# A change to a kernel

A Trainium2 kernel in raw Bass. Each change is traced through the code before it is run; then its result is given, and at the end why.

## The inputs

From the reference program:

~~~python
D_MODEL = 1024
BATCH = 1
SEQ = 256
DEPTH = 4
N_MIXERS = 3
GRID_W = 64
D_FF = 2816
NORM_EPS = 1e-6
HG_HEADS = 8
HG_DK = D_MODEL // HG_HEADS
HG_DV = D_MODEL // HG_HEADS
HG_CHUNK = 16
NA_HEADS = 16
NA_HEAD_DIM = D_MODEL // NA_HEADS
NA_WIN_R = 8
NA_WIN_C = 16
MLA_HEADS = 16
MLA_Q_LORA = 768
MLA_KV_LORA = 256
MLA_NOPE = 64
MLA_ROPE = 32
MLA_V = 64
ROPE_THETA = 10000.0
Q_BLOCK = 128
N_A = (DEPTH + 2) // 3
N_B = (DEPTH + 1) // 3
N_C = DEPTH // 3
NEG_INF = -1e30
DEPTH_2 = 2
HEAD_DIM = 64
CONV_CH = 256
CONV_K = 31
SC_CH = 256
SC_K = 3
SWA_Q_HEADS = 4
SWA_KV_HEADS = 2
WINDOW = 128
BLOCK = 128
FOX_HEADS = 4
N_BUCKETS = 32
MAX_DISTANCE = 128
N_BRANCH = 4
EPS = 1e-6
NEG_INF_2 = -1e30
SWA_COLS = (SWA_Q_HEADS + 2 * SWA_KV_HEADS) * HEAD_DIM
FOX_COLS = 3 * FOX_HEADS * HEAD_DIM + FOX_HEADS
SPLITS = tuple(int(s) for s in np.cumsum(_SIZES)[:-1])
IN_COLS = int(sum(_SIZES))
_drawn_inputs = setup_inputs
def setup_inputs(seed=0):
    out = dict(first_inputs(seed))
    for name, value in second_inputs(seed + 1).items():
        if name != "x":
            out[name + "_2"] = value
    return out
def setup_inputs(seed=0):
    import zlib
    import numpy as np
    out = dict(_drawn_inputs(seed))
    spreads = {}
    factors = {'na_q_norm': 8.0,
     'na_k_norm': 8.0,
     'mla_q_a_norm': 8.0,
     'mla_kv_a_norm': 8.0,
     'mla_q_norm': 8.0,
     'mla_k_norm': 8.0,
     'conf_dw_b_2': 4.549,
     'conf_ln_g_2': 45.752,
     'conf_ln_b_2': 113.125,
     'swa_q_norm_2': 50.442,
     'swa_k_norm_2': 56.626,
     'swa_sink_2': 200.0,
     'fox_q_norm_2': 54.164,
     'fox_k_norm_2': 58.955,
     'ffn2_norm_2': 12.257,
     'rel_bias_2': 49.096,
     'ffn1_norm_2': 8.0,
     'b_forget_2': 28.056,
     'mix_norm_2': 2.68}
    for name, (base, spread) in spreads.items():
        noise = np.random.default_rng([zlib.crc32(name.encode()), seed]).standard_normal(out[name].shape)
        drawn = base * np.exp(spread * noise) if base else spread * noise
        out[name] = __import__('jax').numpy.asarray(drawn.astype(out[name].dtype))
    for name, factor in factors.items():
        out[name] = (out[name] * factor).astype(out[name].dtype)
    return out
~~~

## The kernel

This version passes the check below. Parts that the changes do not touch are left out, as marked.

~~~python
from contextlib import ExitStack
import numpy as np
import concourse.bass as bass
from concourse import mybir
F32 = mybir.dt.float32
F32R = mybir.dt.float32r
BF16 = mybir.dt.bfloat16
U8 = mybir.dt.uint8
ACT = mybir.ActivationFunctionType
ALU = mybir.AluOpType
AX_X = mybir.AxisListType.X
P = 128
T = 256
# ... lines 14 to 21 left out
LOW = 3
# ... lines 23 to 25 left out
SLAB = TILES * P
NEG = -1e30
HG_HEADS = 8
HG_LAYERS = (0, 3)
HALVES = (1, 2, 4, 8, 16, 32, 64)
GROUP = HG_HEADS // 2
TREE_STEPS = ([("own", 0)] + [(n, 0) for n in range(7)] + [("own", 1), ("across", 0)] + [(n, 1) for n in range(6)]
# ... lines 33 to 36 left out
NA_HEADS = 16
NA_DIM = 64
# ... lines 39 to 41 left out
MLA_HEADS = 16
MLA_Q = 768
MLA_KV = 256
NOPE = 64
ROPE = 32
# ... lines 47 to 56 left out
MIXERS = ["hg", "na", "mla", "hg", "branches", "branches"]
def plan():
    at, out = 0, []
    for kind in MIXERS:
# ... lines 61 to 63 left out
        at = ffn2 + FFN_SLABS
# ... lines 65 to 67 left out
PARAMS = {}
def _params():
    at = 0
# ... lines 71 to 82 left out
N_PARAMS = _params()
CONSTS = {}
# ... lines 85 to 91 stand in the diff
        at += width
    return at
N_CONSTS = _consts()
# ... lines 95 to 98 left out
    def up(self, sem, n=1):
        self[sem] = self.get(sem, 0) + n
        return self[sem]
    def now(self, sem):
        return self.get(sem, 0)
def build(nc, W, PRM, CST, START, RPB, XIN, OUT, TOE_ROWS, TOE):
    ctx = ExitStack()
    with ctx:
        def sb(name, shape, dt=F32):
            return ctx.enter_context(nc.sbuf_tensor(name, shape, dt))
        def sem(name):
            return ctx.enter_context(nc.semaphore(name))
# ... lines 111 to 115 left out
        cst = sb("cst", [P, N_CONSTS])
# ... lines 117 to 119 left out
        gs = sb("gs", [P, 2, T])
        sg = sb("sg", [P, 2, T])
        ends = sb("ends", [P, 2 * KC, T], F32R)
# ... lines 123 to 125 left out
        rstd = sb("rstd", [P, T])
        rstdT = sb("rstdT", [P, TT])
# ... lines 128 to 133 stand in the diff
        oml = sb("oml", [P, 2, HG_HEADS])
        noml = sb("noml", [P, 2, HG_HEADS])
        lbt = sb("lbt", [P, 6 * HG_HEADS])
        zero16 = sb("zero16", [1, 4 * P], BF16)
        small = sb("small", [P, 8, 8])
        work = sb("work", [P, 10 * KC * T])
        acc = [ctx.enter_context(nc.psum_tensor(f"acc{i}", [P, 2, T], F32)) for i in range(4)]
        wide = ctx.enter_context(nc.psum_tensor("wide", [P, 4, 2, T], F32))
# ... lines 142 to 173 left out
        evac = sem("evac")
# ... lines 175 to 178 left out
        root_ready = sem("root_ready")
        spread_done = sem("spread_done")
# ... lines 181 to 183 left out
        guess_ready = sem("guess_ready")
# ... lines 185 to 211 left out
        def par(name, i=0, n=1, p=P):
            a, _ = PARAMS[name]
            return prm[0:p, a + i:a + i + n]
        def con(name, i=0, n=None, p=P):
            a, w = CONSTS[name]
            return cst[0:p, a + i:a + i + (w if n is None else n)]
        ident = con("ident")
        ones = con("ones")
        def region(at, n=1):
# ... lines 221 to 225 left out
        def backwards(ap):
            dims = [list(d) for d in ap.ap]
            step, n = dims[-1]
# ... lines 229 to 235 left out
        def halves(ap):
            return ap.rearrange("p a (b t) -> p (a b) t", b=2)
        def half64(h):
            return slice(64 * (h % 2), 64 * (h % 2) + 64)
# ... lines 240 to 249 left out
        hg_o, hg_sq = act3(0), act3(3)
# ... lines 251 to 255 left out
        squares_at = {"na": [bits(8, 2), bits(8, 3)], "branches": [bits(3, 0), bits(3, 1)]}
# ... lines 257 to 262 left out
        ml_krr, ml_sqr, ml_krot = act3(4)[:, 0, :], act3(4)[:, 1:5, :], act3(4)[:, 5, :]
        ml_rkv, ml_rq = act3(4)[:, 6, :], act3(4)[:, 7, :]
        ml_sqk, ml_qg = act3(0)[:, 0, :], act3(1)[:, 0:4, :]
        ml_v = region(6).rearrange("p (a n) -> p a n", a=TT)
        ml_sqn = act3(7)
# ... lines 268 to 287 left out
        def _(sp):
            half = SLAB // 2
# ... lines 290 to 305 left out
            sp.dma_start(raw[:, 0, 0:half], W[0][:, 0:half]).then_inc(first_half, 16)
            sp.dma_start(raw[:, 0, half:SLAB], W[0][:, half:SLAB]).then_inc(slab_loaded[0], 16)
            sp.dma_start(raw[:, 1, :], W[1]).then_inc(slab_loaded[1], 16)
            sp.dma_start(cst[:, :], CST).then_inc(consts_loaded, 16)
# ... lines 310 to 332 left out
        def _(pe):
# ... lines 334 to 347 left out
            def bank():
                n = n_prod[0]
                n_prod[0] += 1
                if n >= 2:
                    pe.wait_ge(evac, n - 1)
                return prod[n % 2]
# ... lines 354 to 392 left out
            def project(s, rhs=operand, **kw):
                slab_in(s)
                chunks(bank(), s, rhs, **kw).then_inc(slab_done, 1)
# ... lines 396 to 491 left out
            def attention(kind, heads, scores, values):
# ... lines 493 to 496 left out
                def step(i, between=None):
# ... lines 498 to 532 left out
            def hg(s):
# ... lines 534 to 537 left out
                def sums(name):
                    n = TREE_STEP[name]
                    if n >= 2:
                        kind, g = TREE_STEPS[n - 2]
                        if (kind, g) in COPIES:
                            pe.wait_ge(copied, b_copied + COPIES[kind, g])
                        elif kind == "out":
                            pe.wait_ge(mix_taken, b_out + g + 1)
                        else:
                            pe.wait_ge(tree_taken, b_taken + 7 * g + kind + 1)
# ... lines 548 to 552 left out
                def own_tokens(g):
                    pe.wait_ge(tree_ready, b_grown + GROWN["own", g])
# ... lines 555 to 559 left out
                def level(n, g):
                    half = HALVES[n]
# ... lines 562 to 592 left out
                def output_sums(g):
                    b = stat_bank()
# ... lines 595 to 610 stand in the diff
                    project(s + 6 + n)
                    level(n, 0)
                token_columns()
                out = [bank() for _ in range(TT)]
# ... lines 615 to 631 left out
                q0 = output_sums(0)
# ... lines 633 to 635 left out
                q1 = output_sums(1)
                output_spread(q0)
                output_spread(q1)
# ... lines 639 to 643 left out
                for j in range(1, 4):
                    project(s + 20 + j, mixed)
# ... lines 646 to 666 stand in the diff
                q, b = n_stat[0] % 2, stat_bank()
                for j in range(2, 5):
# ... lines 669 to 686 left out
                step = attention("na", NA_HEADS,
# ... lines 688 to 692 left out
                step(0)
                step(1)
                value_part(out, s + 11, 1)
                for i in range(2, NA_HEADS // 2 + 3):
                    step(i)
                pe.wait_ge(ot_ready, ot_base + NA_HEADS // 2)
# ... lines 699 to 707 stand in the diff
                c.up(mix_ready, 9 + 2)
                c.up(norm_ready, 1 + 4 + 2 + 2)
                def up(s):
                    project(s, mixed, k_chunks=6)
                def keys_and_values(s):
                    slab_in(s)
                    for u in range(2):
                        chunks(bank(), s, lambda k: mixed(6 + k), k_chunks=2, first=8 * u).then_inc(mid_done, 1)
# ... lines 716 to 721 left out
                def rotate(mixed_by_now, sources):
                    pe.wait_ge(mix_ready, mixes + mixed_by_now)
                    b = bank()
                    for i, src in enumerate(sources):
                        last = nc.tensor.matmul(b[:, i, :], con("rot"), src, start=True, stop=True)
                    last.then_inc(rot_done, 1)
# ... lines 728 to 748 stand in the diff
                project(s + 2)
                pe.wait_ge(sq_ready, c.up(sq_ready))
                stats([(ones, ml_sq[:, 6 + i, :]) for i in range(2)])
# ... lines 752 to 754 left out
                stats([(ones, ml_sq[:, i, :]) for i in range(MLA_Q // P)])
# ... lines 756 to 765 left out
                qk = key_sums()
                up(s + 8)
                q0, b = n_stat[0] % 2, stat_bank()
                query_sums(0, b, 0)
# ... lines 770 to 776 stand in the diff
                    pe.wait_ge(norm_ready, norms + 1 + g + 1)
                    spread_ropes(qk, g, [(i, acc[g][:, i, :]) for i in range(2)])
# ... lines 779 to 781 left out
                q1, b = n_stat[0] % 2, stat_bank()
                query_sums(1, b, 0)
                rotate(11, [ml_qg[:, 2 + i, :] for i in range(2)])
                pe.wait_ge(root_ready, c.up(root_ready))
                ropes = bank()
# ... lines 787 to 793 stand in the diff
                pe.wait_ge(evac, roped)
                step = attention("mla", MLA_HEADS,
                                 lambda h, tt: [(ml_qn[half64(h), h // 2, tt * P:(tt + 1) * P], ml_kn[half64(h), h // 2, :]),
                                                (ml_qr[part32(h), h // 4, tt * P:(tt + 1) * P], ml_kr[part32(h), h // 4, :])],
                                 lambda h, kt: ml_v[:, kt, h * 64:(h + 1) * 64])
                def second_half():
                    pe.wait_ge(root_ready, c.up(root_ready))
                    b = bank()
# ... lines 802 to 808 stand in the diff
                step(1)
                step(2)
                pe.wait_ge(var_ready, n_stat[0])
                step(3, second_half)
                for i in range(4, MLA_HEADS // 2 + 3):
                    step(i)
# ... lines 815 to 933 left out
        def _(act):
# ... lines 935 to 941 left out
            def root(width, rows=P):
                tables("natural_log_exp_and_others")
                q = n_stat[0] % 2
                n_stat[0] += 1
                act.wait_ge(var_ready, c.up(var_ready))
                nc.scalar.activation(guess[0:rows, q, 0:width], var[0:rows, q, 0:width], ACT.Ln).then_inc(act_step, 1)
                act.wait_ge(act_step, c.up(act_step))
                nc.scalar.activation(guess[0:rows, q, 0:width], guess[0:rows, q, 0:width], ACT.Exp, scale=-0.5).then_inc(guess_ready, 1)
# ... lines 950 to 967 left out
            def complete(gain, signal, s=None):
                for j in range(4):
                    act.wait_ge(signal, c.up(signal))
# ... lines 971 to 1016 left out
            def attention(heads, kind):
# ... lines 1018 to 1020 left out
                def step(i):
# ... lines 1022 to 1037 left out
            def hg(s, which, gain):
# ... lines 1039 to 1101 left out
                    ahead(s + 13 + n)
                    sigmoid(sg[:, :, :], gs[:, :, :])
# ... lines 1104 to 1112 stand in the diff
                complete(gain, evac, s + 20)
            def head_square(kind, j, src, taken=None):
# ... lines 1115 to 1117 left out
                square(squares_at[kind][j % 2], src)
            def na(s, gain):
                root(T)
                base = c.now(sq_taken)
                taken = {2: base + 1, 3: base + 2, 4: base + 3, 6: base + 4, 7: base + 5}
                for j in range(8):
# ... lines 1124 to 1134 stand in the diff
                step = attention(NA_HEADS, "na")
                step(0)
                step(1)
                ahead(s + 11)
                for i in range(2, NA_HEADS // 2 + 3):
                    step(i)
                complete(gain, evac, s + 12)
            def mla(s, gain):
# ... lines 1143 to 1164 left out
                evacuated_square(ml_sqk, ml_krr)
                for j in range(2):
                    for u in range(2):
                        m = 2 * j + u
                        evacuated_square(ml_sqn[:, 2 * m:2 * m + 2, :], ml_kn[:, 2 * m:2 * m + 2, :])
                        c.up(evac)
                    ahead(s + 5 + j)
                    if j == 0:
# ... lines 1173 to 1179 stand in the diff
                evacuated_square(ml_sqn[:, 2:4, :], ml_qn[:, 2:4, :])
# ... lines 1181 to 1187 stand in the diff
                evacuated_square(ml_sqn[:, 6:8, :], ml_qn[:, 6:8, :])
                ahead(s + 12)
# ... lines 1190 to 1196 stand in the diff
            def branches(s, gain, l):
                act.wait_ge(toe_kept, 16)
                act.dma_start(toe, TOE).then_inc(toe_loaded, 16)
                root(T)
                base = c.now(sq_taken)
                for j in range(4):
                    src = (br_q[:, 0:2, :], br_k[:, 0:2, :], br_q[:, 2:4, :], br_k[:, 2:4, :])[j]
                    ahead(s + j)
# ... lines 1205 to 1211 stand in the diff
                act.wait_ge(act_step, c.up(act_step))
                nc.scalar.activation(br_l, br_l, ACT.Ln, bias=con("ones", 0, 1, FOX_HEADS)).then_inc(log_ready, 1)
# ... lines 1214 to 1232 left out
                def turned(i):
                    for u in range(2):
                        act.wait_ge(t_done, c.up(t_done))
                        nc.scalar.activation(probsT[u], acc[2 * (i % 2) + u][:, :, :], ACT.Copy).then_inc(pt_ready, 1)
# ... lines 1237 to 1304 left out
            half = SLAB // 2
            act.wait_ge(first_half, 16)
            nc.scalar.activation(high[:, 0, 0:half], raw[:, 0, 0:half], ACT.Copy).then_inc(first_high, 1)
            act.wait_ge(slab_loaded[0], 16)
            nc.scalar.activation(high[:, 0, half:SLAB], raw[:, 0, half:SLAB], ACT.Copy).then_inc(high_ready, 1)
# ... lines 1310 to 1328 left out
        def _(dve):
# ... lines 1330 to 1333 left out
            def link(ins):
                ins.then_inc(vec_step, 1)
                dve.wait_ge(vec_step, c.up(vec_step))
            def own(ins, signal):
                ins.then_inc(signal, 1)
                dve.wait_ge(signal, c.up(signal))
# ... lines 1340 to 1347 left out
            def low_of(s, i=None):
                dve.wait_ge(high_ready, s + 1 if i is None else i * TURN + (s + 1))
                v.tensor_tensor(low[:, s % LOW, :], raw[:, s % RAW, :], high[:, s % HIGH, :].bitcast(F32),
                                ALU.subtract).then_inc(low_ready, 1)
            def lows(s, n=1):
                for j in range(s + LOW, s + n + LOW):
                    if j < SLABS + SPARE:
                        dve.wait_ge(slab_done, j + 1 - LOW)
                        low_of(j)
            def half_low(s, part, signal):
                if s >= LOW:
                    dve.wait_ge(slab_done, s + 1 - LOW)
                cols = slice(part * SLAB // 2, (part + 1) * SLAB // 2)
                v.tensor_tensor(low[:, s % LOW, cols], raw[:, s % RAW, cols], high[:, s % HIGH, cols].bitcast(F32),
                                ALU.subtract).then_inc(signal, 1)
            def variance(width, n, factor=1.0, rows=P):
                q = n_stat[0] % 2
                n_stat[0] += 1
                dve.wait_ge(stat_done, c.up(stat_done))
                v.tensor_scalar(var[0:rows, q, 0:width], stat[q][0:rows, :, :].rearrange("p a t -> p (a t)")[:, 0:width],
                                factor / n, factor * EPS, ALU.mult, ALU.add).then_inc(var_ready, 1)
                c.up(var_ready)
                return q
            def inverse_root(q, width, out=None, signal=None, rows=P):
                dve.wait_ge(guess_ready, c.up(guess_ready))
                y, w, t = guess[0:rows, q, 0:width], var[0:rows, q, 0:width], newt[0:rows, 0:width]
                out = y if out is None else out
                link(v.scalar_tensor_tensor(t, y, -0.5, y, ALU.mult, ALU.mult))
# ... lines 1376 to 1381 stand in the diff
                                       ALU.mult, ALU.subtract).then_inc(xg_ready, 1)
            def split(src, at, n, signal, out=None):
                h, rest = out or (xh, xl)
                link(v.tensor_copy(h[:, at:at + n, :], src))
                own(v.tensor_tensor(rest[:, at:at + n, :], src, h[:, at:at + n, :].bitcast(F32), ALU.subtract), signal)
            def low_part(chunk, gain):
                dve.wait_ge(xh_ready, c.up(xh_ready))
                v.scalar_tensor_tensor(xl[:, chunk, :], x[:, chunk, :], par(gain, chunk), xh[:, chunk, :].bitcast(F32),
                                       ALU.mult, ALU.subtract).then_inc(xg_ready, 1)
            def token_norm(s, low_early=False):
# ... lines 1392 to 1397 left out
                v.tensor_tensor(sqsum, x_squares[:, 0, :], x_squares[:, 1, :], ALU.add).then_inc(sum_ready, 1)
                if not low_early:
                    half_low(s + 1, 1, low_ready)
                if s == 0:
                    dve.wait_ge(toe_row, 1)
                    v.tensor_copy(toe_rows, acc[0][0:SWA_HEADS, :, :].rearrange("p a t -> p (a t)")).then_inc(toe_rows_done, 1)
                q = variance(T, D)
                dve.wait_ge(high_ready, s + 3)
                if s + 2 >= LOW:
                    dve.wait_ge(slab_done, s + 3 - LOW)
# ... lines 1408 to 1425 left out
            def residual(s, gain):
                for j in range(4):
                    b = product(s + j)
                    pair = x[:, 2 * j:2 * j + 2, :]
                    v.tensor_tensor(pair, pair, b[:, :, :], ALU.add).then_inc(evac, 1)
# ... lines 1431 to 1438 left out
            def ffn(s0, gain, low_early, between=None):
# ... lines 1440 to 1463 left out
                with dve.Fori(0, (FI - 1) // 2) as i:
                    for u in range(2):
# ... lines 1466 to 1470 left out
                        v.tensor_tensor(gs[:, :, :], gates[:, :, 0, :], gs[:, :, :], ALU.add).then_inc(vec_step, 1)
# ... lines 1472 to 1476 left out
                        scale_by_token()
# ... lines 1478 to 1483 stand in the diff
                        dve.wait_ge(vec_step, i * 10 + (t0 + 5 * u + 4))
# ... lines 1485 to 1491 stand in the diff
                c.up(rest_copied, 2 * (FI - 1))
                n_prod[0] += 2 * (FI - 1)
                for j in range(4):
# ... lines 1495 to 1499 left out
                    ins = v.scalar_tensor_tensor(pair, acc[j][:, :, :], 0.5, pair, ALU.mult, ALU.add)
# ... lines 1501 to 1510 left out
            def attention(heads, kind, scale=None, bias=None):
                probs, _ = buffers[kind]
                pairs = heads // 2
                def largest(h):
                    st, b = small[:, h % 4, :], acc[h % 4][:, :, :]
                    dve.wait_ge(s_done, c.up(s_done))
                    if bias is not None:
                        added = bias(h)
                        k = added.shape[-1]
                        rows = b.rearrange("p a (r k) -> p (a r) k", k=k)
# ... lines 1521 to 1529 left out
                def step(i):
# ... lines 1531 to 1541 left out
            def head_norms(outs):
                for j, (out, gain) in enumerate(outs):
                    dve.wait_ge(spread_done, c.up(spread_done))
                    v.scalar_tensor_tensor(out, out, par(gain), acc[j][:, :, :], ALU.mult, ALU.mult).then_inc(norm_ready, 1)
                    c.up(norm_ready)
            def hg(s, which, gain):
# ... lines 1548 to 1570 left out
                def grow(n, g):
                    half = HALVES[n]
# ... lines 1573 to 1595 left out
                    if n == 0:
                        dve.wait_ge(copied, b_copied + COPIES["own", g])
# ... lines 1598 to 1610 left out
                def gated_outputs(g):
                    n = TREE_STEP["out", g]
                    dve.wait_ge(vec_step, c.now(vec_step))
                    for i in range(2):
                        b = 2 * g + i
                        dve.wait_ge(sq_ready, c.up(sq_ready))
                        last = v.scalar_tensor_tensor(hg_o[:, 2 * b:2 * b + 2, :], acc[2 * (n % 2) + i][:, :, :],
# ... lines 1618 to 1624 stand in the diff
                        pair = slice(2 * b, 2 * b + 2)
                        dve.wait_ge(spread_done, c.up(spread_done))
                        y = prod[n_prod[0] % 2]
                        n_prod[0] += 1
                        own(v.tensor_tensor(hg_o[:, pair, :], hg_o[:, pair, :], y[:, :, :], ALU.mult), evac)
                        link(v.tensor_copy(oh[:, pair, :], hg_o[:, pair, :]))
# ... lines 1631 to 1671 left out
            def na(s, gain):
                token_norm(s)
                def pair(out, m):
                    return out[:, 2 * m:2 * m + 2, :]
# ... lines 1676 to 1693 stand in the diff
                dve.wait_ge(bias_masked, NA_HEADS)
                step = attention(NA_HEADS, "na", NA_DIM ** -0.5, lambda h: backwards(na_b[:, h].rearrange("p a r k -> p (a r) k")))
                step(0)
                step(1)
                values(s + 11, na_v, 2 * T, 2 * T)
                lows(s + 10)
                step(2)
# ... lines 1701 to 1704 left out
            def mla(s, gain):
# ... lines 1706 to 1726 left out
                def normed(out, gain, bank, signal=norm_ready):
                    dve.wait_ge(spread_done, c.up(spread_done))
                    if gain is None:
                        ins = v.tensor_tensor(out, out, bank[:, :, :], ALU.mult)
                    else:
                        ins = v.scalar_tensor_tensor(out, out, par(gain), bank[:, :, :], ALU.mult, ALU.mult)
                    ins.then_inc(signal, 1)
# ... lines 1734 to 1759 left out
                for j in range(2):
# ... lines 1761 to 1764 left out
                    if j == 0:
                        rotation(ml_kr[:, 0:1, :], act3(4)[:, 5:6, :], 1)
                        inverse_root(latent_root, T, ml_rq)
                    lows(s + 5 + j)
# ... lines 1769 to 1777 stand in the diff
                for m in range(4):
                    normed(pair(ml_kn, m), "mla_kn", acc[m])
                evacuated(pair(ml_qn, 1), product(s + 9), ml_rq)
                lows(s + 9)
                for g in range(2):
# ... lines 1783 to 1792 stand in the diff
                dve.wait_ge(sq_ready, c.up(sq_ready, 3))
                rotation(pair(ml_qg, 1), pair(ml_qr, 1), 2)
# ... lines 1795 to 1797 left out
                for m in range(2):
                    normed(pair(ml_qn, m), "mla_qn", acc[2 + m])
# ... lines 1800 to 1810 stand in the diff
                    n_prod[0] += 1
                    normed(*((pair(ml_qr, 1), None, b) if j == 0 else (pair(ml_qn, 1 + j), "mla_qn", b)), signal=evac)
                for i in range(3, MLA_HEADS // 2 + 4):
                    step(i)
                residual(s + 13, gain)
            def branches(s, l, gain):
# ... lines 1817 to 1822 left out
                for j in range(5):
                    if j < 4:
                        scaled(pairs[j][0], product(s + j)[:, :, :])
                    else:
# ... lines 1827 to 1835 stand in the diff
                link(v.tensor_scalar(br_x, br_x, par(f"bf{l}", 0, 1, FOX_HEADS), None, ALU.add))
                link(v.tensor_scalar(br_ncum, br_x, -1.0, None, ALU.mult))
                own(v.tensor_tensor(br_cum, br_x, br_ncum, ALU.max), aux_ready)
                dve.wait_ge(log_ready, c.up(log_ready))
                link(v.scalar_tensor_tensor(br_x, br_x, 0.0, br_l, ALU.min, ALU.subtract))
                link(v.tensor_tensor_scan(br_l, con("ones", 0, 1, FOX_HEADS).to_broadcast([FOX_HEADS, T]), br_x, 0.0, ALU.mult, ALU.add))
# ... lines 1842 to 1844 left out
                probs, _ = buffers["branches"]
# ... lines 1846 to 2015 left out
            half_low(0, 1, low_ready)
# ... lines 2017 to 2022 stand in the diff
                link(v.tensor_tensor(rest, lbt[:, n:2 * n], lbt[:, 2 * n:3 * n], ALU.add))
                link(v.tensor_tensor(rest, rest, lbt[:, 3 * n:4 * n], ALU.add))
                link(v.tensor_tensor(whole, rest, lbt[:, 0:n], ALU.add))
                link(v.reciprocal(whole, whole))
                link(v.tensor_tensor(lbs[:, 1, :], rest, whole, ALU.mult))
                link(v.memset(lbs[:, 0, :], 0.0))
                link(v.tensor_scalar(oml[:, :, :], lbs[:, :, :], -1.0, 1.0, ALU.mult, ALU.add))
                link(v.tensor_scalar(noml[:, :, :], lbs[:, :, :], -1.0, None, ALU.add))
# ... lines 2031 to 2046 left out
        def _(pool):
            pool.wait_ge(start_loaded, 16)
            pool.wait_ge(toe_loaded, 16 * TT)
            for tt in range(TT):
                nc.gpsimd.tensor_tensor(toe[:, tt, :, :], toe[:, tt, :, :],
                                        over(start_const[:, SWMASK + tt * T:SWMASK + (tt + 1) * T], SWA_HEADS),
                                        ALU.add).then_inc(toe_masked, 1)
            pool.wait_ge(consts_loaded, 16)
            pool.wait_ge(bias_loaded, 16 * 16)
            for h in range(NA_HEADS):
                b = na_b[:, h].rearrange("p a r k -> p (a r) k")
                nc.gpsimd.tensor_tensor(b, b, over(con("namask"), 4 * TT), ALU.add).then_inc(bias_masked, 1)
            steps = 0
            for l in range(LAYERS_2):
                s = STAGES[LAYERS_1 + l][1]
                pool.wait_ge(low_ready, s + 8 + LOW + 1)
                out = br_conv[:, 1, :]
                nc.gpsimd.tensor_scalar(out, br_u[:, 1, 0:T], par(f"dw{l}", CONV_K), par(f"dwb{l}", 1), ALU.mult, ALU.add).then_inc(pool_step, 1)
                steps += 1
                for k in range(1, CONV_K):
# ... lines 2067 to 2069 left out
                    ins = nc.gpsimd.tensor_tensor(out, out, br_tap, ALU.add)
# ... lines 2071 to 2076 left out
                for br in (1, 2):
                    pool.wait_ge(low_ready, s + 24 + br + LOW + 1)
                    if br == 2:
                        pool.wait_ge(added, 2 * l + 1)
                    nc.gpsimd.tensor_tensor(br_m, br_m, act3(4 + br), ALU.add).then_inc(added, 1)
def tiles(w, k_chunks, width=P):
# ... lines 2083 to 2085 left out
    at = 0
# ... lines 2087 to 2093 left out
def token_major(stream, s, w, k_per_slab):
    rows = w.reshape(-1, P, w.shape[1])
    for j in range(0, len(rows), k_per_slab):
        fill(stream, s + j // k_per_slab, list(rows[j:j + k_per_slab]))
def ffn_slabs(stream, s, w_gate, w_up, w_down):
# ... lines 2099 to 2103 left out
    for i, (kind, f) in enumerate(order):
# ... lines 2105 to 2107 left out
        else:
            features(stream, s + i, (w_gate if kind == "g" else w_up)[:, f * n:(f + 1) * n])
def constants():
    c = np.zeros((P, N_CONSTS), np.float32)
    start = np.zeros((P, N_START), np.float32)
    def put(name, a):
        at, w = CONSTS[name]
        c[:a.shape[0], at:at + a.shape[1]] = a
    i = np.arange(P)
# ... lines 2117 to 2126 stand in the diff
        if o % ROPE < half:
            rot[o + half, o] = -1.0
        else:
            rot[o - half, o] = 1.0
    put("rot", rot)
    freq = np.float32(10000.0) ** (-np.arange(half, dtype=np.float32) / np.float32(half))
    ang = t.astype(np.float32)[None] * freq.astype(np.float32)[:, None]
    put("cos", np.tile(np.cos(ang.astype(np.float32)), (P // half, 1)))
    put("sin", np.tile(np.sin(ang.astype(np.float32)), (P // half, 1)))
# ... lines 2136 to 2138 left out
    put("namask", np.tile(np.where(inside, 0.0, NEG), (2, 1))[:, ::-1])
# ... lines 2140 to 2162 left out
def layout(z):
    stream = np.zeros((SLABS + SPARE, P, SLAB), np.float32)
    prm = np.zeros((P, N_PARAMS), np.float32)
    def put(name, a):
        at, w = PARAMS[name]
        prm[:a.shape[0], at:at + a.shape[1]] = a
# ... lines 2169 to 2172 left out
    for layer, (s1, sm, s2) in enumerate(STAGES):
# ... lines 2174 to 2185 left out
        kind = MIXERS[layer]
# ... lines 2187 to 2222 left out
        else:
# ... lines 2224 to 2248 left out
            put(f"sink{l2}", np.tile(z["swa_sink_2"][l2][None], (P, 1)))
# ... lines 2250 to 2254 left out
    for n in "qk":
        g = z[f"mla_{n}_norm"][0]
        put(f"mla_{n}n", twice(g[:NOPE]))
        put(f"mla_{n}r", np.tile(g[NOPE:], 4)[:, None])
# ... lines 2259 to 2283 left out
~~~

## The check

Each version is built for the chip and then run in the instruction-level simulator with its race detector on. The run must end, and the outputs must be finite and agree with the reference within bounds. A version can fail by a data race, a semaphore race, a deadlock, NaN or inf, wrong values, a read of memory that it has not written, or a refusal by the build. The simulator fills memory that was never written with NaN and refuses most reads of bytes that still belong to an earlier tile.

## Change 1, to the kernel above

~~~diff
--- before.py
+++ after.py
@@ -85,7 +85,7 @@
 def _consts():
     at = 0
     for name, width in (
-        [("ident", P), ("ones", P), ("heads", 38), ("whole", 38), ("ropes", 36), ("spread", 4 * P), ("rot", P)]
+        [("ident", P), ("ones", P), ("heads", 70), ("whole", 70), ("ropes", 68), ("spread", 4 * P), ("rot", P), ("remainder", 1), ("halves", 2)]
         + [("cos", T), ("sin", T), ("namask", GRID_W), ("fxmask", TT * T), ("select", FOX_HEADS)]
     ):
         CONSTS[name] = (at, width)
@@ -128,6 +128,8 @@
         var = sb("var", [P, 2, T])
         guess = sb("guess", [P, 2, T])
         newt = sb("newt", [P, 2 * T])
+        roots = sb("roots", [P, 2, T], F32R)
+        select = sb("select", [P, 2, 4 * P], F32R)
         sqsum = newt[:, 0:T]
         hid = newt.rearrange("p (a t) -> p a t", a=2)
         lbs = sb("lbs", [P, 2, HG_HEADS])
@@ -595,16 +597,13 @@
                     for j in range(2):
                         pe.wait_ge(sq_ready, c.up(sq_ready))
                         for i in range(2):
-                            at = 2 * j + i
-                            last = nc.tensor.matmul(b[0:32, 0, :], con("whole", 6 - 2 * at, 32), hg_sq[:, GROUP * g + at, :],
-                                                    start=(at == 0), stop=(at == 3))
+                            last = nc.tensor.matmul(b[half64(i), 0, :], con("whole", 6 - 2 * j, 64), hg_sq[:, GROUP * g + 2 * j + i, :],
+                                                    start=(j == 0), stop=(j == 1))
                     last.then_inc(stat_done, 1)
                     return (n_stat[0] - 1) % 2
                 def output_spread(q):
                     pe.wait_ge(root_ready, c.up(root_ready))
-                    for j in range(2):
-                        b = bank()
-                        spread(q, [(2 * j + i, b[:, i, :]) for i in range(2)])
+                    spread_pairs(q, 0, [bank() for _ in range(2)])
                 own_tokens(0)
                 level(0, 0)
                 for n in range(1, 6):
@@ -646,21 +645,20 @@
             def head_sums(kind, j, b):
                 pe.wait_ge(sq_ready, c.up(sq_ready))
                 for i in range(2):
-                    g, at = (2 * j + i) // 4, (2 * j + i) % 4
-                    last = nc.tensor.matmul(b[32 * g:32 * g + 32, 0, :], con("heads", 6 - 2 * at, 32), squares_at[kind][j % 2][:, i, :],
-                                            start=(at == 0), stop=(at == 3))
+                    last = nc.tensor.matmul(b[half64(i), 0, :], con("heads", 6 - 2 * j, 64), squares_at[kind][j % 2][:, i, :],
+                                            start=(j == 0), stop=(j == 3))
                 last.then_inc(stat_done if j == 3 else sq_taken, 1)
-            def spread(q, chunks_out):
-                for chunk, out in chunks_out:
-                    g, at = chunk // 4, chunk % 4
-                    a, _ = CONSTS["spread"]
-                    rows = slice(32 * g, 32 * g + 8)
-                    last = nc.tensor.matmul(out, cst[rows, a + at * P:a + (at + 1) * P], guess[rows, q, 0:T], start=True, stop=True)
-                last.then_inc(spread_done, 1)
+            def spread(q, g, at, out, rows, step=1):
+                return nc.tensor.matmul(out, select[rows, g, step * at * P:step * (at + 1) * P:step], roots[rows, q, :], start=True, stop=True)
+            def spread_pairs(q, j, banks):
+                for b in banks:
+                    for i in range(2):
+                        last = spread(q, i, j, b[:, i, :], slice(0, P))
+                    last.then_inc(spread_done, 1)
+                    j += 1
             def spread_heads(q):
                 pe.wait_ge(root_ready, c.up(root_ready))
-                for j in range(4):
-                    spread(q, [(2 * j + i, acc[j][:, i, :]) for i in range(2)])
+                spread_pairs(q, 0, acc)
             def na(s):
                 opening(s, False)
                 normed = c.now(norm_ready)
@@ -699,9 +697,11 @@
                 out_projection(s + 12)
             def spread_ropes(q, g, chunks_out):
                 for at, out in chunks_out:
-                    a, _ = CONSTS["spread"]
-                    rows = slice(32 * g, 32 * g + 8)
-                    last = nc.tensor.matmul(out, cst[rows, a + 2 * P * at:a + 2 * P * (at + 1):2], guess[rows, q, 0:T], start=True, stop=True)
+                    last = spread(q, g, at, out, half64(g), 2)
+                last.then_inc(spread_done, 1)
+            def spread_latent(q, chunks_out):
+                for chunk, out in chunks_out:
+                    last = spread(q, chunk // 4, chunk % 4, out, half64(chunk // 4))
                 last.then_inc(spread_done, 1)
             def mla(s):
                 mixes, norms = c.now(mix_ready), c.now(norm_ready)
@@ -728,21 +728,22 @@
                 def key_sums():
                     q, b = n_stat[0] % 2, stat_bank()
                     pe.wait_ge(sq_ready, c.up(sq_ready, 5))
+                    for at in range(4):
+                        for g in range(2):
+                            nc.tensor.matmul(b[half64(g), 0, :], con("heads", 6 - 2 * at, 64), ml_sqn[:, 4 * g + at, :],
+                                             start=(at == 0), stop=False)
                     for g in range(2):
-                        for at in range(4):
-                            nc.tensor.matmul(b[32 * g:32 * g + 32, 0, :], con("heads", 6 - 2 * at, 32), ml_sqn[:, 4 * g + at, :],
-                                             start=(at == 0), stop=False)
-                        last = nc.tensor.matmul(b[32 * g:32 * g + 32, 0, :], ones[0:ROPE, 0:32], ml_sqk[0:ROPE, :], start=False, stop=True)
+                        last = nc.tensor.matmul(b[half64(g), 0, :], ones[0:ROPE, 0:64], ml_sqk[0:ROPE, :], start=False, stop=True)
                     last.then_inc(stat_done, 1)
                     return q
                 def query_sums(half, b, part):
                     pe.wait_ge(sq_ready, c.up(sq_ready))
                     for i in range(2):
                         if part == 0:
-                            nc.tensor.matmul(b[0:32, 0, :], con("ropes", 4 - 4 * i, 32), ml_sqr[:, 2 * half + i, :], start=(i == 0), stop=False)
+                            nc.tensor.matmul(b[0:64, 0, :], con("ropes", 4 - 4 * i, 64), ml_sqr[:, 2 * half + i, :], start=(i == 0), stop=False)
                         else:
                             at = 2 * part - 2 + i
-                            last = nc.tensor.matmul(b[0:32, 0, :], con("heads", 6 - 2 * at, 32), ml_sqn[:, 4 * half + at, :], start=False, stop=(at == 3))
+                            last = nc.tensor.matmul(b[0:64, 0, :], con("heads", 6 - 2 * at, 64), ml_sqn[:, 4 * half + at, :], start=False, stop=(at == 3))
                     if part == 2:
                         last.then_inc(stat_done, 1)
                 opening(s, False)
@@ -770,7 +771,7 @@
                 rotate(10, [ml_qg[:, i, :] for i in range(2)])
                 pe.wait_ge(root_ready, c.up(root_ready))
                 for j in range(4):
-                    spread(qk, [(2 * j + i, acc[j][:, i, :]) for i in range(2)])
+                    spread_latent(qk, [(2 * j + i, acc[j][:, i, :]) for i in range(2)])
                 up(s + 9)
                 query_sums(0, b, 1)
                 for g in range(2):
@@ -787,7 +788,7 @@
                 roped = n_prod[0]
                 spread_ropes(q0, 0, [(i, ropes[:, i, :]) for i in range(2)])
                 for j in range(2):
-                    spread(q0, [(2 * j + i, acc[2 + j][:, i, :]) for i in range(2)])
+                    spread_latent(q0, [(2 * j + i, acc[2 + j][:, i, :]) for i in range(2)])
                 up(s + 12)
                 query_sums(1, b, 1)
                 pe.wait_ge(norm_ready, norms + 1 + 4 + 2 + 2)
@@ -802,7 +803,7 @@
                     spread_ropes(q1, 0, [(i, b[:, i, :]) for i in range(2)])
                     for j in range(2):
                         b = bank()
-                        spread(q1, [(2 * j + i, b[:, i, :]) for i in range(2)])
+                        spread_latent(q1, [(2 * j + i, b[:, i, :]) for i in range(2)])
                     pe.wait_ge(evac, n_prod[0])
                 step(0)
                 query_sums(1, b, 2)
@@ -1104,9 +1105,9 @@
                 tables("natural_log_exp_and_others")
                 output_squares(0)
                 copy(("across", 1), hg_ao)
-                root(T, 32)
+                root(T)
                 output_squares(1)
-                root(T, 32)
+                root(T)
                 c.up(evac, 4)
                 c.up(tree_ready, len(GROWN))
                 c.up(tree_done, len(TREE_STEPS))
@@ -1124,11 +1125,11 @@
                     ahead(s + j)
                     head_square("na", j, (na_q if j < 4 else na_k)[:, 2 * (j % 4):2 * (j % 4) + 2, :], taken.get(j))
                     if j == 4:
-                        root(T, 64)
+                        root(T)
                 c.up(sq_taken, 6)
                 c.up(var_ready)
                 ahead(s + 8)
-                root(T, 64)
+                root(T)
                 n_stat[0] += 1
                 c.up(evac, 4)
                 ahead(s + 9, 2)
@@ -1173,7 +1174,7 @@
                         c.up(evac)
                 ahead(s + 7)
                 evacuated_square(ml_sqr[:, 0:2, :], ml_qr[:, 0:2, :])
-                root(T, 64)
+                root(T)
                 ahead(s + 8)
                 evacuated_square(ml_sqn[:, 0:2, :], ml_qn[:, 0:2, :])
                 c.up(evac)
@@ -1181,7 +1182,7 @@
                 ahead(s + 9)
                 ahead(s + 10)
                 evacuated_square(ml_sqr[:, 2:4, :], ml_qr[:, 2:4, :])
-                root(T, 32)
+                root(T, 64)
                 ahead(s + 11)
                 evacuated_square(ml_sqn[:, 4:6, :], ml_qn[:, 4:6, :])
                 c.up(evac, 2)
@@ -1190,7 +1191,7 @@
                 c.up(evac, 3)
                 step = attention(MLA_HEADS, "mla")
                 step(0)
-                root(T, 32)
+                root(T, 64)
                 for i in range(1, MLA_HEADS // 2 + 3):
                     step(i)
                 complete(gain, evac, s + 13)
@@ -1205,7 +1206,7 @@
                     head_square("branches", j, src, base + j - 1 if j >= 2 else None)
                 c.up(sq_taken, 3)
                 ahead(s + 4)
-                root(T, 64)
+                root(T)
                 ahead(s + 5, 2)
                 act.wait_ge(aux_ready, c.up(aux_ready))
                 nc.scalar.activation(br_l, br_cum, ACT.Exp, scale=-1.0).then_inc(act_step, 1)
@@ -1376,6 +1377,15 @@
                 link(v.tensor_tensor(t, t, w, ALU.mult))
                 own(v.scalar_tensor_tensor(out, t, 1.5, y, ALU.add, ALU.mult), signal or vec_step)
                 return out
+            def head_roots(q, rows=P):
+                dve.wait_ge(guess_ready, c.up(guess_ready))
+                y, w, t, root = guess[0:rows, q, :], var[0:rows, q, :], newt[0:rows, 0:T], newt[0:rows, T:2 * T]
+                both = roots[0:rows, q, :]
+                link(v.scalar_tensor_tensor(t, y, -0.5, y, ALU.mult, ALU.mult))
+                link(v.tensor_tensor(t, t, w, ALU.mult))
+                v.scalar_tensor_tensor(root, t, 1.5, y, ALU.add, ALU.mult)
+                link(v.scalar_tensor_tensor(both, t, 1.5, y, ALU.add, ALU.mult))
+                own(v.scalar_tensor_tensor(both, both.bitcast(F32), con("remainder", p=rows), root, ALU.mult, ALU.add), root_ready)
             def next_norm(chunk, gain):
                 link(v.tensor_scalar(xh[:, chunk, :], x[:, chunk, :], par(gain, chunk), None, ALU.mult))
                 v.scalar_tensor_tensor(xl[:, chunk, :], x[:, chunk, :], par(gain, chunk), xh[:, chunk, :].bitcast(F32),
@@ -1478,6 +1488,7 @@
                         low_of(s + LOW, i)
                         dve.wait_ge(rest_copied, i * 4 + (r0 + 2 * u + 2))
                         v.tensor_tensor(hid[:, :, :], ups[:, :, 0, :], hid[:, :, :], ALU.add).then_inc(evac, 1)
+                        low_of(s + 1 + LOW, i)
                         dve.wait_ge(vec_step, i * 10 + (t0 + 5 * u + 3))
                         dve.wait_ge(evac, i * 4 + (e0 + 2 * u + 2))
                         v.tensor_tensor(hid[:, :, :], hid[:, :, :], sg[:, :, :], ALU.mult).then_inc(vec_step, 1)
@@ -1485,7 +1496,6 @@
                         split_hidden(1 - u)
                         dve.wait_ge(vec_step, i * 10 + (t0 + 5 * u + 5))
                         split_rest(1 - u)
-                        low_of(s + 1 + LOW, i)
                 c.up(evac, 2 * (FI - 1))
                 c.up(sig_ready, FI - 1)
                 c.up(vec_step, 5 * (FI - 1))
@@ -1618,7 +1628,7 @@
                                                       par(f"hg_g{HG_LAYERS[which]}"), hg_sg[b], ALU.mult, ALU.mult)
                     own(last, mix_taken)
                 def output_root():
-                    inverse_root(variance(T, P, rows=32), T, signal=root_ready, rows=32)
+                    head_roots(variance(T, P))
                 def normed_outputs(g):
                     for i in range(2):
                         b = 2 * g + i
@@ -1676,18 +1686,18 @@
                 for j in range(8):
                     scaled(pair(na_q if j < 4 else na_k, j % 4), product(s + j)[:, :, :])
                     if j == 4:
-                        q = variance(T, NA_DIM, rows=64)
+                        q = variance(T, NA_DIM)
                     if j == 5:
-                        inverse_root(q, T, signal=root_ready, rows=64)
+                        head_roots(q)
                     if j == 7:
                         head_norms([(pair(na_q, m), "na_q") for m in range(4)])
                     lows(s + j)
                 c.up(sq_ready, 8)
                 columns(q)
                 lows(s + 8)
-                k = variance(T, NA_DIM, rows=64)
+                k = variance(T, NA_DIM)
                 n_stat[0] += 1
-                inverse_root(k, T, signal=root_ready, rows=64)
+                head_roots(k)
                 values(s + 9, na_v, 2 * T, 0)
                 lows(s + 9)
                 head_norms([(pair(na_k, m), "na_k") for m in range(4)])
@@ -1769,9 +1779,9 @@
                 evacuated(pair(ml_qr, 0), product(s + 7), ml_rq)
                 gained(0)
                 lows(s + 7)
-                k = variance(T, NOPE + ROPE, rows=64)
+                k = variance(T, NOPE + ROPE)
                 evacuated(pair(ml_qn, 0), product(s + 8), ml_rq)
-                inverse_root(k, T, signal=root_ready, rows=64)
+                head_roots(k)
                 lows(s + 8)
                 dve.wait_ge(sq_ready, c.up(sq_ready, 1 + 3 + 1 + 4 + 1))
                 rotation(pair(ml_qg, 0), pair(ml_qr, 0), 2)
@@ -1783,10 +1793,10 @@
                     dve.wait_ge(spread_done, c.up(spread_done))
                     v.tensor_tensor(pair(ml_kr, g), over(ml_krot, 2), acc[g][:, :, :], ALU.mult).then_inc(norm_ready, 1)
                     c.up(norm_ready)
-                q = variance(T, NOPE + ROPE, float(NOPE + ROPE), rows=32)
+                q = variance(T, NOPE + ROPE, float(NOPE + ROPE), rows=64)
                 evacuated(pair(ml_qr, 1), product(s + 10), ml_rq)
                 gained(1)
-                inverse_root(q, T, signal=root_ready, rows=32)
+                head_roots(q, 64)
                 lows(s + 10)
                 evacuated(pair(ml_qn, 2), product(s + 11), ml_rq)
                 lows(s + 11)
@@ -1800,11 +1810,11 @@
                 evacuated(pair(ml_qn, 3), product(s + 12), ml_rq)
                 step = attention(MLA_HEADS, "mla")
                 step(0)
-                q = variance(T, NOPE + ROPE, float(NOPE + ROPE), rows=32)
+                q = variance(T, NOPE + ROPE, float(NOPE + ROPE), rows=64)
                 lows(s + 12)
                 c.up(sq_ready, 2)
                 step(1)
-                inverse_root(q, T, signal=root_ready, rows=32)
+                head_roots(q, 64)
                 step(2)
                 for j in range(3):
                     b = prod[n_prod[0] % 2]
@@ -1827,9 +1837,9 @@
                         own(v.tensor_tensor(br_x, product(s + 4)[0:FOX_HEADS, 0, :], rstd[0:FOX_HEADS, :], ALU.mult), evac)
                     lows(s + j)
                 c.up(sq_ready, 4)
-                q = variance(T, 64, rows=64)
+                q = variance(T, 64)
                 columns()
-                inverse_root(q, T, signal=root_ready, rows=64)
+                head_roots(q)
                 values(s + 6, br_v, 3 * P)
                 lows(s + 5, 2)
                 head_norms(pairs)
@@ -2017,6 +2027,8 @@
             def tables_of_start():
                 dve.wait_ge(consts_loaded, 16)
                 dve.wait_ge(start_loaded, 16)
+                for g in range(2):
+                    v.tensor_scalar(select[:, g, :], con("spread"), con("halves", g, 1), None, ALU.mult)
                 link(v.tensor_copy(levels.rearrange("p n t -> p (n t)"), start_const[:, LEVELS:N_START]))
                 dve.wait_ge(lb_exp, 1)
                 rest, whole = lbt[:, 4 * n:5 * n], lbt[:, 5 * n:6 * n]
@@ -2117,10 +2129,12 @@
     t = np.arange(T)
     put("ident", np.eye(P))
     put("ones", np.ones((P, P)))
-    put("heads", (i[:, None] // 64 + 6 == np.arange(38)[None]) * 1.0)
-    put("whole", (np.arange(38)[None] // 2 == 3) * np.ones((P, 1)))
+    put("heads", ((i[:, None] // 64 + 6) % 32 == np.arange(70)[None] % 32) * 1.0)
+    put("whole", (np.arange(70)[None] % 32 // 2 == 3) * np.ones((P, 1)))
     put("spread", (i[:, None] % 32 == np.arange(4 * P)[None] // 64) * 1.0)
-    put("ropes", (i[:, None] // ROPE + 4 == np.arange(36)[None]) * 1.0)
+    put("ropes", (i[:, None] // ROPE + 4 == np.arange(68)[None] % 32) * 1.0)
+    put("remainder", -1.0 * (i[:, None] % 64 >= 32))
+    put("halves", (i[:, None] // 64 == np.arange(2)[None]) * 1.0)
     half = ROPE // 2
     rot = np.zeros((P, P))
     for o in range(P):
~~~

### Trace

**Step 1. Inventory, in diff order.**
- `_consts`: `heads`, `whole` and `ropes` each grow by 32 columns; `remainder` (1) and `halves` (2) are new.
- SBUF: new `roots` [P,2,T] and `select` [P,2,4P], both F32R.
- PE hg: head sums go to `b[half64(i), 0, :]`; `output_spread` takes both banks first.
- PE `head_sums`, `spread`, `spread_pairs`, `spread_heads`: same row layout; spreads read `select` and `roots`, not `cst` and `guess`.
- PE mla: `spread_ropes`, `spread_latent`, `key_sums`, `query_sums` use 64-row halves.
- ACT: `root` row counts become 128 or 64.
- DVE: new `head_roots`, using `newt` in both halves, `roots`, `vec_step`, `root_ready`.
- DVE ffn loop: `low_of(s + 1 + LOW, i)` moves earlier.
- DVE hg, na, mla, branches: `head_roots` replaces `inverse_root`, with new rows in `variance`.
- DVE start: two writes of `select`. `constants()`: new tables.

**Step 2. Do the widened tables put each sum in the right rows?** `heads` is one where `(i//64 + 6) % 32 == col % 32`, so its ones are in columns 6, 7, 38, 39. With at=0, `con("heads", 6, 64)` takes columns 6..69: output rows 0, 1, 32, 33. With at=3 it takes 0..63: rows 6, 7, 38, 39. The last column, 69, lies inside width 70.
`whole` has the same columns for every input row; j=0 gives rows 0, 1, 32, 33 and j=1 rows 2, 3, 34, 35.
`ropes` has columns 4..7 and 36..39 of 68. With i=0 columns 4..67 give rows 0..3 and 32..35; with i=1 columns 0..63 give rows 4..7 and 36..39. Each row of sums therefore exists twice in its 64 rows, 32 apart.

**Step 3. Does the spread pick the matching chunk?** `spread` is one where `i % 32 == col // 64`, and `select[:, g, :]` keeps only partitions with `i // 64 == g`. In `head_sums`, chunk 2j+i goes to half i at index j. `spread_pairs` calls `spread(q, i, j, b[:, i, :], slice(0, P))`, selecting half i, rows 2j, 2j+1 and their copies. For j=3, columns 384..511 pick rows 6, 7, 38, 39.
In hg the chunk is `GROUP * g + 2 * j + i`, and the two banks carry j=0 and j=1.
Latent keys put chunk 4g+at in half g; `spread_latent` uses `chunk // 4, chunk % 4, half64(chunk // 4)`. Chunk 5 gives half 1, at=1, as `key_sums` wrote it. Queries use chunks 0..3, half 0 only.
`spread_ropes` with step 2 reads 256·at to 256·(at+1); output partition m takes row 4·at + m//32. For at=1 it ends at 512, the width. Layouts agree.

**Step 4. Is the value right through two copies?** In `head_roots` the last instruction is `both * remainder + root`. For rows with `i % 64 < 32`, `remainder` is -0.0, so the result is `root` rounded to F32R. For the others it is -1, so the result is `root` minus its rounded value. The selector is 0 or 1, and the matmul adds both parts in fp32, restoring nearly full precision.

**Step 5. Are unused rows finite?** All 64 columns of each sum matmul are written, zeros included. Full-width `variance(T, ...)` calls follow sums into both halves; 64-row calls follow `query_sums`, which writes `b[0:64]`. A zero sum gives EPS (or 96·EPS), hence a finite root of at most about 1000, times zero in `select`. The mla row limit matches: `root(T, 64)`, `rows=64`, `head_roots(q, 64)`, and `half64(0)` for the reads. No NaN path appears.

**Step 6. PSUM accumulation.** `head_sums` opens two groups in one bank: partitions 0..63 and 64..127, each with `start=(j == 0)`. The Trainium skill's PSUM page says a start clears the bank over the quadrants written, and groups in different quadrants are independent. `key_sums` at at=0 starts g=0 in quadrants 0, 1 and g=1 in quadrants 2, 3; the closing K=32 matmuls have `start=False`. `query_sums` starts only at i=0, part 0. Each spread bank of the latent path uses one g, since 2j and 2j+1 never straddle 4, so one bank does not receive two different 64-row tiles from it.

**Step 7. Ordering inside `head_roots`.** The write of `root` carries no increment; the next instruction is linked, and the reader follows that wait. VectorE is strict FIFO by the Trainium skill's PSUM page, so the later instruction's completion covers the earlier write. `both` is linked before the in-place read. `own(..., root_ready)` gives one increment, as the replaced `inverse_root(..., signal=root_ready)` did, so PE's `c.up(root_ready)` counts hold. The extra `vec_step` is counted by `c.up`, and the ffn loop offsets come from variables.

**Step 8. Reuse of `roots`, `guess`, `newt`.** In mla the slots go qk = a, q0 = 1-a, q1 = a. Before q1's `head_roots`, DVE has waited on the four `normed(pair(ml_kn, m), ...)` spreads and the rope spreads, so PE has read slot a. In na, `head_norms` for queries waits all four spreads. ACT rewrites `guess[q]` only after a later `var_ready`, issued by DVE after its own reads. `newt[:, T:2*T]` is also part of `hid`, which the ffn uses; `sqsum` is in the lower half, which `inverse_root` already overwrote. Every printed writer of that half is DVE.

**Step 9. First writer of `select`.** `tables_of_start` waits `consts_loaded`, writes both halves, then links a later copy. PE first reads after a `root_ready` that DVE posts far later. `con("halves", g, 1)` and `con("remainder", p=rows)` are [rows, 1] scalars in `cst`. F32R outputs are written by VectorE and paired with F32R in the matmul.

**Step 10. Two banks at once in hg.** With first bank n, the waits are `evac` ≥ n-1 and ≥ n. Neither needs product n itself evacuated, and the old code met both before its second bank. DVE frees product n-1 before it uses product n. For q1 both q0 outputs must be evacuated, which `normed_outputs(0)` does in order. No cycle.

**Step 11. The moved `low_of`.** It overwrites slab s+1's low slot. It now follows `rest_copied ≥ i*4 + (r0 + 2*u + 2)`, the wait guarding the read of `ups`, product of slab s+1. If ACT's copy follows the whole product, the slot is free. It also waits `high_ready` for s+4 before the hidden multiply. A cycle would need ACT to hold that slab's high until it sees the multiply; the ACT loop is left out, so neither half is fully closed.

**Step 12. Space.** Growth per partition is 2048 + 4096 + 99·4 = 6540 bytes. The total cannot be formed, as RAW, HIGH and several buffers are left out.

**Step 13. Weighing.** No printed line gives a certain fault. The riskiest new access is PE's read of `roots` and `select`; `own(..., root_ready)` against `pe.wait_ge(root_ready, c.up(root_ready))` closes it. What remains is the moved `low_of` against the unseen ACT loop, then SBUF space. The forecast is a pass.

Verdict before the run: it passes the check (chance of passing: 78 in 100).

### Result

The version passed the check. It also gave the right result on a Trainium2 chip.

## Why change 1 passed

A near version failed with a data race:

~~~text
PsumBankConflict: PSUM bank conflict (core 0): PE WRITE(wide) and the earlier PE WRITE(wide) both use PSUM bank 4, partitions 0-31, and nothing orders them: the earlier instruction is PE instruction #2339 and engine PE is only synchronized with PE instructions through #2334. PSUM collision: two Tensor Engine matmuls from different row tiles (stationary operands at SBUF partitions 0 and 64, tiling mode 64x128) write the same PSUM bank quadrant (partitions 0-127 and 0-127) without ordering. The PE array runs different row tiles of one tiling mode concurrently; on trn2 this is NRT error 1004 (PSUM_COLLISION) at 4 or more fp32 columns per matmul and silently wrong sums at 1-2 columns.
[cut]
~~~

From that version to this one:

~~~diff
--- before.py
+++ after.py
@@ -86,5 +86,5 @@
     at = 0
     for name, width in (
-        [("ident", P), ("ones", P), ("heads", 70), ("whole", 70), ("ropes", 68), ("spread", 4 * P), ("rot", P), ("remainder", 1)]
+        [("ident", P), ("ones", P), ("heads", 70), ("whole", 70), ("ropes", 68), ("spread", 4 * P), ("rot", P), ("remainder", 1), ("halves", 2)]
         + [("cos", T), ("sin", T), ("namask", GRID_W), ("fxmask", TT * T), ("select", FOX_HEADS)]
     ):
@@ -130,5 +130,5 @@
         newt = sb("newt", [P, 2 * T])
         roots = sb("roots", [P, 2, T], F32R)
-        select = sb("select", [P, 4 * P], F32R)
+        select = sb("select", [P, 2, 4 * P], F32R)
         sqsum = newt[:, 0:T]
         hid = newt.rearrange("p (a t) -> p a t", a=2)
@@ -649,16 +649,15 @@
                                             start=(j == 0), stop=(j == 3))
                 last.then_inc(stat_done if j == 3 else sq_taken, 1)
-            def spread(q, g, at, out, step=1):
-                rows = half64(g)
-                return nc.tensor.matmul(out, select[rows, step * at * P:step * (at + 1) * P:step], roots[rows, q, :], start=True, stop=True)
+            def spread(q, g, at, out, rows, step=1):
+                return nc.tensor.matmul(out, select[rows, g, step * at * P:step * (at + 1) * P:step], roots[rows, q, :], start=True, stop=True)
             def spread_pairs(q, j, banks):
-                for b, i in ((0, 0), (1, 1), (0, 1), (1, 0)):
-                    last = spread(q, i, j + b, banks[b][:, i, :])
-                    if b != i:
-                        last.then_inc(spread_done, 1)
+                for b in banks:
+                    for i in range(2):
+                        last = spread(q, i, j, b[:, i, :], slice(0, P))
+                    last.then_inc(spread_done, 1)
+                    j += 1
             def spread_heads(q):
                 pe.wait_ge(root_ready, c.up(root_ready))
-                for j in (0, 2):
-                    spread_pairs(q, j, acc[j:j + 2])
+                spread_pairs(q, 0, acc)
             def na(s):
                 opening(s, False)
@@ -699,9 +698,9 @@
             def spread_ropes(q, g, chunks_out):
                 for at, out in chunks_out:
-                    last = spread(q, g, at, out, 2)
+                    last = spread(q, g, at, out, half64(g), 2)
                 last.then_inc(spread_done, 1)
             def spread_latent(q, chunks_out):
                 for chunk, out in chunks_out:
-                    last = spread(q, chunk // 4, chunk % 4, out)
+                    last = spread(q, chunk // 4, chunk % 4, out, half64(chunk // 4))
                 last.then_inc(spread_done, 1)
             def mla(s):
@@ -2029,5 +2028,6 @@
                 dve.wait_ge(consts_loaded, 16)
                 dve.wait_ge(start_loaded, 16)
-                v.tensor_copy(select[:, :], con("spread"))
+                for g in range(2):
+                    v.tensor_scalar(select[:, g, :], con("spread"), con("halves", g, 1), None, ALU.mult)
                 link(v.tensor_copy(levels.rearrange("p n t -> p (n t)"), start_const[:, LEVELS:N_START]))
                 dve.wait_ge(lb_exp, 1)
@@ -2135,4 +2135,5 @@
     put("ropes", (i[:, None] // ROPE + 4 == np.arange(68)[None] % 32) * 1.0)
     put("remainder", -1.0 * (i[:, None] % 64 >= 32))
+    put("halves", (i[:, None] // 64 == np.arange(2)[None]) * 1.0)
     half = ROPE // 2
     rot = np.zeros((P, P))
~~~

The easiest place to break was the row tile behind each PSUM bank. `spread_pairs` fills one bank from two halves of `roots`: `b[:, 0, :]` takes half 0 and `b[:, 1, :]` half 1. This version calls `spread(q, i, j, b[:, i, :], slice(0, P))`, so both matmuls contract over all 128 partitions. The half is chosen by data: `select[:, g, :]` is `con("spread")` times `con("halves", g, 1)`, zero on the other 64 rows. No two row tiles meet in that bank.

The near version chose the half with `rows = half64(g)` and the order `((0, 0), (1, 1), (0, 1), (1, 0))`. Bank 0 received a matmul from partitions 0 to 63, later one from 64 to 127, with no wait between. The message names that shape: stationary operands at partitions 0 and 64, tiling mode 64x128, in `wide` bank 4. It does not name the source lines; the likely site is `output_spread`, whose banks come from `bank()`.

The rule stands in the message and on the skill's PSUM page: different row tiles may not write one bank at the same time, and software must order them. `spread_latent` still uses 64-row tiles, but each call fills a bank from one half only.

The trace in hindsight. The outcome was right, but its stated main risk was not the real one. Step 3 quoted the deciding argument, `slice(0, P)`, for the choice of chunk only. Step 6 asked the row-tile question for the latent path alone, "one bank does not receive two different 64-row tiles from it", and left `spread_pairs` and the later `spread_ropes` write to `acc[1]` unasked; the latter follows `pe.wait_ge(norm_ready, norms + 1 + g + 1)`. Step 13 ranked `root_ready` highest.

The last claim of step 6 is false as worded. Within one call a bank takes one half, but `acc[2]` and `acc[3]` receive half 1 from `spread_latent(qk, ...)` and later half 0 from `spread_latent(q0, ...)`. They are safe because PE first waits for the `root_ready` that DVE posts after `normed(pair(ml_kn, m), "mla_kn", acc[m])` has read those banks. Steps 11 and 12 rested on left-out lines, as they said; steps 8 and 9 also lean on unseen writers and placement. The pass settles the moved `low_of` and the space for this build, and the chip run gave the right result.

To carry over. When a change makes matmuls contract over part of the partitions, list for each PSUM bank quadrant the row tiles of one tiling mode that write it, and require one such row tile per bank quadrant, or a wait or an explicit drain between them.
